# A change to a kernel

A Trainium2 kernel in raw Bass. Each change is traced through the code before it is run; then its result is given, and at the end why.

## The inputs

From the reference program:

~~~python
D_MODEL = 1024
BATCH = 1
SEQ = 256
DEPTH = 2
DEC_BATCH = 8
DEC_SEQ = 1
PAST_LEN = 256
PAGE_SIZE = 128
N_META = 16
N_A_LAYERS = DEPTH // 2
N_B_LAYERS = DEPTH - N_A_LAYERS
A_HEADS = 4
A_DK_TOT = D_MODEL // 2
A_DV_TOT = D_MODEL
A_DK = A_DK_TOT // A_HEADS
A_DV = A_DV_TOT // A_HEADS
A_GATE_RANK = 16
A_GATE_TAU = 16.0
A_CHUNK = 64
A_IN = 2 * A_DK_TOT + 2 * A_DV_TOT + A_GATE_RANK
B_HEADS = 16
B_HD = D_MODEL // B_HEADS
B_QBLOCK = 128
KV_IN = 2 * D_MODEL + B_HEADS
D_FF = ((8 * D_MODEL // 3 + 255) // 256) * 256
EPS = 1e-6
kernel_name = 'gla_fox_yoco_macaron_meta_step'
~~~

The reference program's inputs, by name, type and shape:

~~~text
x_prompt: float32 [1, 256, 1024]
x_sample: float32 [8, 1, 1024]
state_gla: float32 [1, 8, 4, 128, 256]
cache_k: float32 [20, 128, 16, 64]
cache_v: float32 [20, 128, 16, 64]
cache_logf: float32 [20, 128, 16]
page_table: int32 [8, 2]
meta_tokens: float32 [16, 1024]
norm_ffn1: float32 [2, 1024]
ffn1_w_gate: float32 [2, 1024, 2816]
ffn1_w_up: float32 [2, 1024, 2816]
ffn1_w_down: float32 [2, 2816, 1024]
norm_mix: float32 [2, 1024]
norm_ffn2: float32 [2, 1024]
ffn2_w_gate: float32 [2, 1024, 2816]
ffn2_w_up: float32 [2, 1024, 2816]
ffn2_w_down: float32 [2, 2816, 1024]
gla_w_in: float32 [1, 1024, 3088]
gla_w_alpha2: float32 [1, 16, 512]
gla_b_alpha: float32 [1, 512]
gla_g_head: float32 [1, 256]
gla_w_out: float32 [1, 1024, 1024]
kv_norm: float32 [1024]
kv_w_in: float32 [1024, 2064]
kv_b_f: float32 [16]
fox_w_q: float32 [1, 1024, 1024]
fox_w_out: float32 [1, 1024, 1024]
final_norm: float32 [1024]
~~~

## The kernel

This version passes the check below. Parts that the changes do not touch are left out, as marked.

~~~python
import concourse.bass as bass
from concourse import mybir
from contextlib import ExitStack
P = 128
D = 1024
KB = D // P
META, SEQ, SMP = 16, 256, 8
PRM = META + SEQ
TOK = PRM + SMP
FF = 2816
FB = FF // P
UPW = KB * P
DNT = FB // 2
DNW = DNT * P
SLOTS = 4
AH, DV = 4, 256
# ... lines 17 to 22 stand in the diff
SEGS = []
for _name in ("ffn0", "gla", "ffn1", "kv", "ffn2", "fox", "ffn3"):
    if _name.startswith("ffn"):
        SEGS += [(_name + "_up", 2 * FB, KB), (_name + "_down", 2 * KB, DNT)]
# ... lines 27 to 32 left out
CHUNK0, UNIT0, COUNT, TILES, NEXT = {}, {}, {}, {}, {}
_c = _u = 0
for _i, (_name, _n, _t) in enumerate(SEGS):
# ... lines 36 to 38 left out
    _u += _n if _name.endswith(("_up", "_in", "_q")) else 0
MIX0 = {"gla_in": 0, "gla_out": 24, "kv_in": 32, "fox_q": 48, "fox_out": 56}
GAINS = ("ffn0", "gla", "ffn1", "kv", "ffn2", "fox", "ffn3", "final")
GAIN = {n: i for i, n in enumerate(GAINS)}
# ... lines 43 to 69 stand in the diff
            fox += [("s", h + 1, 0), ("s", h + 1, 1)]
        if h < BH // 2:
            fox += [("kt", 2 * h, 0), ("kt", 2 * h, 1), ("pt", h), ("kt", 2 * h + 1, 0), ("kt", 2 * h + 1, 1)]
        elif h == BH // 2:
            fox += [("lf", 0), ("lown", 0), ("pt", h), ("sct", 0)]
        elif h == BH // 2 + 1:
            fox += [("pt", h), ("pdt", 0)]
# ... lines 77 to 84 stand in the diff
    return plan
def build(nc, x_all, up_w, down_w, mix_w, small, level_masks, state_in, cache_k, cache_v, cache_f, table,
          y_out, k_out, v_out, lf_out, state_prompt, state_sample):
    f32, f32r = mybir.dt.float32, mybir.dt.float32r
    i32, bf16 = mybir.dt.int32, mybir.dt.bfloat16
    ALU, ACT = mybir.AluOpType, mybir.ActivationFunctionType
    AX = mybir.AxisListType
    PLAN = misc_plan()
    n_phys = cache_k.shape[0]
    ctx = ExitStack()
    with ctx:
        def sb(name, shape, dt=f32, where=ctx):
            return where.enter_context(nc.sbuf_tensor(name, shape, dt))
        def sem(name):
            return ctx.enter_context(nc.semaphore(name))
# ... lines 100 to 103 left out
        XG = sb("XG", [P, KB, TOK])
        XH = sb("XH", [P, KB, TOK], f32r)
        XL = sb("XL", [P, KB, TOK], f32r)
# ... lines 107 to 115 left out
        Vs = sb("Vs", [SMP, D])
# ... lines 117 to 119 left out
        def part(name):
            return const[:, COL[name][0]:COL[name][1]]
        ident = part("ident")
# ... lines 123 to 125 left out
        with ExitStack() as s:
            HH = sb("HH", [P, FB, TOK], f32r, s)
            HL = sb("HL", [P, FB, TOK], f32r, s)
# ... lines 129 to 132 left out
        with ExitStack() as s:
            QKVR = sb("QKVR", [P, 24, TOK], f32, s)
            BB = sb("BB", [P, AH, TOK], f32, s)
            EE = sb("EE", [P, AH, TOK], f32, s)
            M1 = sb("M1", [P, AH, TOK], f32, s)
            ST = sb("ST", [P, AH * (PRM + 144)], f32, s)
            ST2 = sb("ST2", [META, AH, META], f32, s)
            ela = sb("ela", [P, AH, SMP], f32, s)
            a_s = sb("a_s", [RANK, TOK], f32, s)
        ST0 = ST[:, 0:AH * PRM].rearrange("p (h t) -> p h t", h=AH)
        ST1 = ST[:, AH * PRM:].rearrange("p (h t) -> p h t", h=AH)
        Q, K, V, R = (QKVR[:, 0:4, :], QKVR[:, 4:8, :], QKVR[:, 8:16, :], QKVR[:, 16:24, :])
# ... lines 145 to 155 stand in the diff
            Qf = sb("Qf", [P, KB, TOK], f32, s)
            PP = sb("PP", [P, 2, P + 2 * P + PRM], f32, s)
            PTs = sb("PTs", [P, 2, PRM + 144 + META], f32, s)
            NM = sb("NM", [P, 2, 3], f32, s)
# ... lines 160 to 175 left out
            CB = sb("CB", [3 * 32, PRM], bf16, s)
            pick = sb("pick", [3 * 32, BH], bf16, s)
            ident_b = sb("ident_b", [P, P], bf16, s)
            tri_b = sb("tri_b", [P, P], bf16, s)
        CD = PD
# ... lines 181 to 187 stand in the diff
        hi_ready, lo_ready = sem("hi_ready"), sem("lo_ready")
        chunk_used = sem("chunk_used")
        bank_free = sem("bank_free")
        x_new = sem("x_new")
        ss_ready, rs_ready, rs_sq = sem("ss_ready"), sem("rs_ready"), sem("rs_sq")
# ... lines 193 to 200 stand in the diff
        b_ready, d_ready, e_ready, m_ready, m_used = (sem(n) for n in (
# ... lines 202 to 209 stand in the diff
        rh_in, rh_out = sem("rh_in"), sem("rh_out")
        kvout, lf_in, lf_ready, lf_done = sem("kvout"), sem("lf_in"), sem("lf_ready"), sem("lf_done")
        ones_ready, ela_ready, qb_zero, fo_done = sem("ones_ready"), sem("ela_ready"), sem("qb_zero"), sem("fo_done")
        qb_ready, nm_ready, p_ready, pn_ready = sem("qb_ready"), sem("nm_ready"), sem("p_ready"), sem("pn_ready")
        pt_ready, fo_ready = sem("pt_ready"), sem("fo_ready")
        page_in = [sem(f"page_in{i}") for i in range(PAGES)]
        qk_done = sem("qk_done")
        lfp_in, sc_ready, sd_ready, pd_ready, pe_ready, pv_done = (sem(n) for n in (
            "lfp_in", "sc_ready", "sd_ready", "pd_ready", "pe_ready", "pv_done"))
        po_read, masks_in = sem("po_read"), sem("masks_in")
        tab_in, y_ready, y_done = sem("tab_in"), sem("y_ready"), sem("y_done")
        block = ctx.enter_context(nc.Block())
        def full(eng, key):
            b, n = PLAN[key]
            eng.wait_ge(misc_full[b], n + 1)
            return misc[b]
        def freed(ins, key):
            ins.then_inc(misc_free[PLAN[key][0]], 1)
        def taken(eng, key):
            b, n = PLAN[key]
            eng.wait_ge(misc_free[b], n + 1)
# ... lines 231 to 244 left out
        def _(sp):
            def load_pages():
                n = SMP * NPG
                sp.wait_ge(tab_in, 16)
                sp.wait_ge(x_new, 2 + KB * 4)
                for i in range(2 * n):
                    if i >= PAGES:
# ... lines 252 to 254 left out
                        else:
                            sp.wait_ge(pv_done, (j - n) // NPG + 1)
# ... lines 257 to 259 left out
                    sp.dma_start(PG[i % PAGES][:, :], (cache_k if i < n else cache_v)[page]).then_inc(page_in[i % PAGES], 16)
            sp.dma_start(const[:, :], small).then_inc(const_in, 16)
            sp.dma_start(X[:, :, :], x_all.rearrange("k p t -> p k t")).then_inc(x_in, 16)
            for s in range(SLOTS):
                sp.dma_start(raw[s][:, 0:UPW], up_w[s]).then_inc(raw_in[s], 16)
            for seg, n, tiles in SEGS:
                if tiles == DNT:
                    src, first = down_w, int(seg[3]) * 2 * KB
                elif seg.endswith("_up"):
                    src, first = up_w, int(seg[3]) * 2 * FB
                else:
                    src, first = mix_w, MIX0[seg]
                skip = SLOTS if CHUNK0[seg] == 0 else 0
                if seg == "fox_out":
                    skip = SLOTS
                    for s in range(SLOTS):
                        sp.wait_ge(lo_ready, CHUNK0[seg] + s + 1 - SLOTS)
                        sp.dma_start(raw[s][:, 0:UPW], src[first + s]).then_inc(raw_in[s], 16)
                    load_pages()
                with sp.Fori(0, (n - skip) // SLOTS) as i:
                    for s in range(SLOTS):
                        sp.wait_ge(lo_ready, i * SLOTS + (CHUNK0[seg] + skip + s + 1 - SLOTS))
                        sp.dma_start(raw[s][:, 0:tiles * P],
                                     src[i * SLOTS + (first + skip + s)]).then_inc(raw_in[s], 16)
            sp.wait_ge(y_ready, KB)
            sp.dma_start(y_out.rearrange("k p t -> p k t"), XG[:, :, :]).then_inc(y_done, 16)
            sp.wait_ge(y_done, 16)
        @block.gpsimd
        def _(pool):
            steps = [0]
            def step(ins):
                steps[0] += 1
                ins.then_inc(pool_step, 1)
                pool.wait_ge(pool_step, steps[0])
            pool.dma_start(masks, level_masks).then_inc(masks_in, 16)
            pool.dma_start(tab[:, :], table).then_inc(tab_in, 16)
            nc.gpsimd.memset(ones[:, :], 1.0).then_inc(ones_ready, 1)
            def square_sum(stage):
                for m in range(KB):
# ... lines 299 to 304 left out
                    steps[0] += 1
                    nc.gpsimd.tensor_tensor(SS[:, :], SS[:, :], SQ[:, 0, :], ALU.add).then_inc(pool_step, 1)
                    pool.wait_ge(pool_step, steps[0])
                pool.sem_inc(ss_ready, 1)
# ... lines 309 to 325 stand in the diff
            square_sum(3)
            pool.wait_ge(bank_free, SLOTS + UNIT0["kv_in"] + 16)
            pool.dma_start(k_out.rearrange("k p t -> p k t"), Kf[:, :, :]).then_inc(kvout, 16)
            pool.dma_start(v_out.rearrange("k p t -> p k t"), Vf[:, :, :]).then_inc(kvout, 16)
# ... lines 330 to 332 left out
            step(nc.gpsimd.memset(QB[:, :, :, :], 0.0))
            step(nc.gpsimd.memset(NM[:, :, :], 0.0))
            step(nc.gpsimd.memset(MX[:, :, :], 0.0))
            step(nc.gpsimd.memset(RW[:, :, :], 1.0))
# ... lines 337 to 344 stand in the diff
        @block.scalar
        def _(act):
            steps = [0]
            def step(ins):
                steps[0] += 1
                ins.then_inc(act_step, 1)
                act.wait_ge(act_step, steps[0])
            def split(seg, half, par):
                w = TILES[seg] * P
                for k in range(2):
# ... lines 355 to 358 left out
                    nc.scalar.copy(w_hi[s][:, 0:w], raw[s][:, 0:w]).then_inc(hi_ready, 1)
            def norm_root(n):
                act.wait_ge(rs_sq, n + 1)
                nc.scalar.activation(RS[:, :], rs_tmp[:, :], ACT.Sqrt).then_inc(rs_ready, 1)
            def prep(name, m):
                n = m + KB * GAIN[name]
                act.wait_ge(xg_ready, n + 1)
                nc.scalar.copy(XH[:, bass.ds(m, 1), :].rearrange("p a t -> p (a t)"),
                                     XG[:, bass.ds(m, 1), :].rearrange("p a t -> p (a t)")).then_inc(xh_ready, 1)
# ... lines 368 to 391 left out
            nc.scalar.activation(EE[:, :, :], EE[:, :, :], ACT.Ln, bias=1.0).then_inc(l_ready, 1)
            act.wait_ge(b_ready, 1)
            nc.scalar.activation(ela[:, :, :], M1[:, :, PRM:TOK], ACT.Exp, scale=1.0 / 16).then_inc(ela_ready, 1)
            in_pairs(act, "gla_in", split, lambda g, half, par: None)
            for i in range(3):
                rows = P if i < 2 else META
                for h in range(2):
                    b = full(act, ("vt", i, h))
                    freed(nc.scalar.copy(Vtok[0:rows, i, h * 512:(h + 1) * 512], b[0:rows, :]), ("vt", i, h))
# ... lines 401 to 411 stand in the diff
                freed(nc.scalar.copy(KE[0:rows, i, :], b[0:rows, :]), ("ke", i))
            for g in range(2):
# ... lines 414 to 428 stand in the diff
            norm_root(3)
            in_pairs(act, "kv_in", split, lambda g, half, par: None)
            act.wait_ge(lf_in, 1)
            step(nc.scalar.activation(lt[:, 1, :], lt[:, 0, :], ACT.Abs))
            step(nc.scalar.activation(lt[:, 1, :], lt[:, 1, :], ACT.Exp, scale=-1.0))
            nc.scalar.activation(lt[:, 1, :], lt[:, 1, :], ACT.Ln, bias=1.0).then_inc(l_ready, 1)
            for i in range(3):
                rows = P if i < 2 else META
# ... lines 437 to 491 left out
        def _(dve):
            steps = [0]
            def step(ins):
                steps[0] += 1
                ins.then_inc(dve_step, 1)
                dve.wait_ge(dve_step, steps[0])
# ... lines 498 to 545 left out
            def ffn(n, after, stage):
                f0, seg = n * FB, f"ffn{n}_up"
                def hidden(f, half, par):
# ... lines 549 to 551 left out
                    nc.vector.tensor_tensor(g_s[:, par, :], bank[2 * par][:, 0:TOK], RS[:, :], ALU.mult).then_inc(g_ready, 1)
                    dve.wait_ge(chunk_used, c + 2)
                    nc.vector.tensor_tensor(u_s[:, par, :], bank[2 * par + 1][:, 0:TOK], RS[:, :],
                                            ALU.mult).then_inc(bank_free, 2)
                    dve.wait_ge(bank_free, u + (SLOTS + 2))
                    dve.wait_ge(sil_ready, f + (f0 + 1))
                    nc.vector.tensor_tensor(h_s[:, par, :], sil[:, par, :], u_s[:, par, :], ALU.mult).then_inc(h_ready, 1)
                    dve.wait_ge(hh_ready, f + (f0 + 1))
                    nc.vector.tensor_tensor(block_of(HL, f), h_s[:, par, :], block_of(HH, f).bitcast(f32),
                                            ALU.subtract).then_inc(hid_ready, 1)
# ... lines 562 to 564 left out
            dve.sem_inc(bank_free, SLOTS)
            dve.sem_inc(x_new, 2)
# ... lines 567 to 586 left out
            dve.sem_inc(b_ready, 1)
# ... lines 588 to 592 left out
            freed(nc.vector.tensor_tensor(ST1[:, :, 0:P], b[:, :].rearrange("p (h t) -> p h t", h=AH),
                                          ident.unsqueeze(1).to_broadcast([P, AH, P]), ALU.mult), ("lv", 0, 1))
            b = full(dve, ("lv", 0, 2))
            freed(nc.vector.tensor_tensor(ST2[:, :, :], b[0:META, 0:AH * META].rearrange("p (h t) -> p h t", h=AH),
# ... lines 597 to 689 stand in the diff
            freed(ins, ("f", 0))
            dve.wait_ge(misc_free[PLAN[("f", 0)][0]], PLAN[("f", 0)][1] + 1)
            nc.vector.tensor_scalar(lt[:, 0, :], lt[:, 2, :], part("bf")[0:BH, :], None, ALU.add).then_inc(lf_in, 1)
            dve.wait_ge(l_ready, 2)
            step(nc.vector.tensor_scalar(lt[:, 0, :], lt[:, 0, :], 0.0, None, ALU.min))
            step(nc.vector.tensor_tensor(LG[:, :], lt[:, 0, :], lt[:, 1, :], ALU.subtract))
            nc.vector.tensor_tensor_scan(CC[:, :], ones[0:BH, :], LG[:, 0:PRM], 0.0, ALU.mult, ALU.add).then_inc(lf_ready, 1)
# ... lines 697 to 701 left out
            dve.wait_ge(bank_free, SLOTS + UNIT0["fox_q"] + KB)
# ... lines 703 to 705 left out
            for k in range(3):
                rows = CB[32 * k:32 * k + BH, :]
# ... lines 708 to 711 left out
            nc.vector.tensor_copy(pick[:, :], part("pick")[0:96, :])
            nc.vector.tensor_copy(ident_b[:, :], ident)
            nc.vector.tensor_copy(tri_b[:, :], part("tri")).then_inc(qb_ready, 1)
# ... lines 715 to 717 left out
            def maxima(h):
# ... lines 719 to 724 left out
                nc.vector.tensor_scalar(NM[:, q, 0:2], MX[:, q, 0:2], -(HD ** -0.5), None, ALU.mult).then_inc(nm_ready, 1)
                b = full(dve, ("s", h, 1))
                step(nc.vector.reduce_max(MX[0:META, q, 2:3], b[0:META, 0:PRM], AX.X))
                nc.vector.tensor_scalar(NM[0:META, q, 2:3], MX[0:META, q, 2:3], -(HD ** -0.5), None,
                                        ALU.mult).then_inc(nm_ready, 1)
# ... lines 730 to 734 left out
            def sampled_scores_out():
                dve.wait_ge(qk_done, SMP * NPG + 1)
                nc.vector.tensor_copy(SC[:, :, :, :].rearrange("p g n h -> p (g n h)"), held[:, 0:2 * P])
                nc.vector.tensor_copy(SO[:, :], held[0:SMP, 2 * P:3 * P]).then_inc(sc_ready, 1)
# ... lines 739 to 741 left out
                freed(nc.vector.tensor_tensor(own_t[:, 0, :], b[:, 0:SMP], part("own"), ALU.mult), ("lown", 0))
# ... lines 743 to 748 left out
                step(nc.vector.tensor_tensor(own_t[:, 1, :], b[:, 2 * P:2 * P + SMP], part("own"), ALU.mult))
# ... lines 750 to 756 left out
            def sampled_probs():
# ... lines 758 to 760 left out
                nc.vector.tensor_scalar(PM[:, :], part("own"), PD[:, 2 * P:2 * P + 1], None, ALU.mult).then_inc(pe_ready, 1)
# ... lines 762 to 766 left out
            for h in range(BH):
# ... lines 768 to 780 left out
                nc.vector.tensor_scalar(PP[0:META, q, 3 * P:], PP[0:META, q, 3 * P:], RW[0:META, q, 2:3], None,
                                        ALU.mult).then_inc(pn_ready, 1)
# ... lines 783 to 788 left out
                if q:
                    dve.wait_ge(fo_done, h + 1)
                    nc.vector.tensor_copy(XG[:, h // 2, 0:PRM], bank[2 + h // 2 % 2][:, 0:PRM]).then_inc(po_read, 1)
            dve.wait_ge(pv_done, SMP)
            ov = held[:, 0:KB * SMP * 2].rearrange("p (k n e) -> p k n e", k=KB, e=2)
            for e in range(2):
# ... lines 795 to 801 stand in the diff
            norm_square(5)
            dve.wait_ge(rs_ready, 6)
            ffn(3, "final", 6)
            norm_square(6)
            dve.wait_ge(rs_ready, 7)
            for m in range(KB):
                nc.vector.scalar_tensor_tensor(XG[:, m, :], X[:, m, :], gain[:, 7 * KB + m:7 * KB + m + 1], RS[:, :],
                                               ALU.mult, ALU.mult).then_inc(y_ready, 1)
        @block.tensor
        def _(pe):
            mm = nc.tensor.matmul
            def empty(key):
                b, n = PLAN[key]
                if n:
                    pe.wait_ge(misc_free[b], n)
                return misc[b]
            def filled(ins, key):
                ins.then_inc(misc_full[PLAN[key][0]], 1)
# ... lines 820 to 826 left out
            def project(seg, act_hi, act_lo, stage=None):
                with pe.Fori(0, COUNT[seg] // SLOTS) as i:
                    for s in range(SLOTS):
                        pe.wait_ge(lo_ready, i * SLOTS + (CHUNK0[seg] + s + 1))
                        if stage:
                            pe.wait_ge(x_new, i * SLOTS + (KB * (stage - 1) + s + 1))
                        else:
                            pe.wait_ge(bank_free, i * SLOTS + (UNIT0[seg] + s + 1))
                        products(bank[s][:, 0:TOK], s, act_hi, act_lo, 0, KB, True, True).then_inc(chunk_used, 1)
            def down(n, stage):
                seg = f"ffn{n}_down"
                pe.wait_ge(hid_ready, FB * (n + 1))
                with pe.Fori(0, COUNT[seg] // SLOTS) as i:
                    for s in range(SLOTS):
                        u = s // 2
                        pe.wait_ge(lo_ready, i * SLOTS + (CHUNK0[seg] + s + 1))
# ... lines 843 to 846 left out
            def stat(n):
# ... lines 848 to 850 left out
            pe.sem_inc(chunk_used, SLOTS)
# ... lines 852 to 867 left out
            pe.wait_ge(bank_free, SLOTS + UNIT0["gla_in"] + 24)
            def token_major(src, names):
                for i in range(3):
                    rows = P if i < 2 else META
# ... lines 872 to 881 left out
            token_major(V, ("vt", "vs"))
            b = empty(("ks", 0))
            for k in range(AH):
# ... lines 885 to 891 stand in the diff
                    r = META if i == 2 else P
                    b = empty(("lv", l, i))
                    for h in range(AH):
                        ins = mm(b[0:r, h * r:(h + 1) * r], left[:, h, i * P:i * P + r], right[:, h, i * P:i * P + r],
                                 start=True, stop=True)
                    filled(ins, ("lv", l, i))
# ... lines 898 to 910 stand in the diff
            for i in range(3):
# ... lines 912 to 918 stand in the diff
                b = empty(("sp", g))
                for h in (2 * g, 2 * g + 1):
                    for i in range(3):
# ... lines 922 to 926 left out
            for o in range(KB):
                h = o // 2
                v = slice(o * P, (o + 1) * P)
                b = empty(("o", o))
# ... lines 931 to 956 stand in the diff
            project("ffn1_up", XH, XL)
            down(1, 3)
            stat(3)
# ... lines 960 to 965 left out
            pe.wait_ge(bank_free, SLOTS + UNIT0["kv_in"] + 16)
# ... lines 967 to 974 left out
            def scores(h):
                r = slice(HD * (h % 2), HD * (h % 2 + 1))
                for i in range(3):
                    rows = P if i < 2 else META
                    keys = min((i + 1) * P, PRM)
# ... lines 980 to 995 left out
            def page_scores(i):
# ... lines 997 to 999 left out
                for j in range(KB):
                    at = g * P + n * BH + 2 * j
# ... lines 1002 to 1027 left out
            def page_values(n):
                first = SMP * NPG + n * NPG
# ... lines 1030 to 1040 left out
            for h in range(BH):
# ... lines 1042 to 1075 left out
                mm(out[:, 0:PRM], Vtok[:, 0, v], PTs[:, q, 0:PRM], start=True, stop=False)
                mm(out[:, P:PRM], Vtok[:, 1, v], PTs[:, q, PRM:PRM + 144], start=False, stop=False)
                mm(out[:, 2 * P:PRM], Vtok[0:META, 2, v], PTs[0:META, q, PRM + 144:PRM + 144 + META],
                   start=False, stop=True).then_inc(fo_done, 1)
# ... lines 1080 to 1086 stand in the diff
            project("ffn3_up", XH, XL)
            down(3, 6)
            stat(6)
def constants():
    import numpy as np
    s, t = np.arange(P)[:, None], np.arange(P)[None, :]
    eye = (s == t).astype(np.float32)
    own = (np.arange(P)[:, None] // BH == np.arange(SMP)[None, :]).astype(np.float32)
    rep = np.zeros((P, P), np.float32)
    rep[:BH] = (np.arange(BH)[:, None] == np.arange(P)[None, :] % BH)
# ... lines 1097 to 1103 stand in the diff
    import concourse.bacc as bacc
    from concourse.bass_utils import run_bass_kernel_spmd
    a = {k: np.asarray(v) for k, v in inputs.items()}
    f32 = np.float32
# ... lines 1108 to 1121 left out
    const, masks = constants()
# ... lines 1123 to 1132 left out
    for name, (lo, hi) in COL.items():
# ... lines 1134 to 1149 left out
    def rows(name):
# ... lines 1151 to 1156 left out
~~~

## The check

Each version is built for the chip and then run in the instruction-level simulator with its race detector on. The run must end, and the outputs must be finite and agree with the reference within bounds. A version can fail by a data race, a semaphore race, a deadlock, NaN or inf, wrong values, a read of memory that it has not written, or a refusal by the build. The simulator fills memory that was never written with NaN and refuses most reads of bytes that still belong to an earlier tile. The race detector takes semaphore waits and drains, with what follows from them, as order. Queue order serves between TensorE's matmuls and transposes, except in the row-tile case below; on another engine it does not order a compute instruction's write after an earlier compute instruction's read, whatever the distance. It also counts as data races, when nothing orders them, two engines on one PSUM bank and 32-partition quadrant, reads included; two matmuls from different row tiles of one tiling mode into one bank and quadrant; and two Pool instructions in which different Q7 cores both read or both write the same 16 partitions, the cores being counted from each operand's start partition. A wait on an engine's compute instruction covers its earlier compute instructions. Most reads of SBUF or PSUM bytes last written under another tensor's name are refused, padding included.

## Change 1, to the kernel above

~~~diff
--- before.py
+++ after.py
@@ -17,6 +17,7 @@
 BH, HD = 16, 64
 RANK = 16
 PAGE, NPG = 128, 2
+GSLOTS = 4
 PAGES = 6
 EPS = 1e-6
 LEVELS = [1, 2, 4, 8, 16, 32, 64]
@@ -43,27 +44,30 @@
 STAGE = {"ffn0": 0, "gla": 1, "ffn1": 2, "kv": 3, "ffn2": 3, "fox": 4, "ffn3": 5, "final": 6}
 COL = {}
 _at = 0
-for _n, _w in (("ident", P), ("mean_d", P), ("mean_dv", P), ("tri", P), ("own", SMP), ("rep", P), ("pick", BH),
+for _n, _w in (("ident", P), ("mean_d", P), ("mean_dv", P), ("tri", P), ("own", SMP), ("sel", SMP), ("rep", P), ("pick", BH),
                ("gain", 8 * KB), ("ghead", 2), ("balpha", AH), ("bf", 1), ("walpha2", 4 * P),
                ("wa", KB * RANK), ("wf", KB * BH)):
     COL[_n] = (_at, _at + _w)
     _at += _w
 NCOL = _at
 def misc_plan():
-    keys = [("stat", 0), ("stat", 1)] + [("a", 0)] + [("z", h) for h in range(AH)]
-    keys += [("vt", i, h) for i in range(3) for h in range(2)]
-    keys += [("vs", 0), ("vs", 1), ("ks", 0)]
-    keys += [("lv", 0, 0), ("lv", 0, 1), ("lv", 0, 2)]
-    for l in LEVELS:
-        keys += [("lv", l, i) for i in range(3 if l <= 8 else 2)]
-    keys += [("lv", 128, 0), ("lv", 256, 0)]
-    keys += [("ke", i) for i in range(3)] + [("sp", 0), ("sp", 1)]
-    keys += [("o", b) for b in range(KB)]
-    keys += [("kv", n, g) for n in range(SMP) for g in range(2)]
-    keys += [("hn", h) for h in range(AH)]
-    keys += [("stat", 2), ("stat", 3), ("f", 0)]
-    keys += [("fvt", i, h) for i in range(3) for h in range(2)] + [("fvs", 0), ("fvs", 1)]
-    keys += [("stat", 4)]
+    first = [("stat", 0), ("stat", 1), ("a", 0)] + [("z", h) for h in range(AH)]
+    gla = [("vt", i, h) for i in range(3) for h in range(2)] + [("vs", 0), ("vs", 1), ("ks", 0)]
+    for l in [0] + LEVELS:
+        gla += [("lv", l, i) for i in range(3 if l <= 8 else 2)]
+    gla += [("lv", 128, 0), ("lv", 256, 0)]
+    gla += [("ke", i) for i in range(3)] + [("sp", 0), ("sp", 1)]
+    gla += [("o", b) for b in range(KB)]
+    gla += [("kv", 0, 0), ("kv", 0, 1)]
+    for n in range(SMP):
+        if n + 1 < SMP:
+            gla += [("kv", n + 1, 0), ("kv", n + 1, 1)]
+        if 1 <= n <= AH:
+            gla += [("hn", n - 1)]
+    gla += [("hns", 0)]
+    middle = [("stat", 2), ("stat", 3), ("f", 0)]
+    middle += [("fvt", i, h) for i in range(3) for h in range(2)] + [("fvs", 0), ("fvs", 1)]
+    middle += [("stat", 4)]
     fox = [("s", 0, 0), ("s", 0, 1)]
     for h in range(BH):
         if h + 1 < BH:
@@ -77,8 +81,8 @@
         else:
             fox += [("pt", h)]
     last = [("stat", 5), ("stat", 6)]
-    count, plan = [0] * 5, {}
-    for part, ring in ((keys, 3), (fox, 5), (last, 3)):
+    count, plan = [0] * 7, {}
+    for part, ring in ((first, 3), (gla, 7), (middle, 3), (fox, 5), (last, 3)):
         for i, k in enumerate(part):
             plan[k] = (i % ring, count[i % ring])
             count[i % ring] += 1
@@ -145,11 +149,13 @@
         KE = V.rearrange("p a t -> p (a t)")[:, 0:3 * AH * P].rearrange("p (i n) -> p i n", i=3)
         SPS = M1[:, :, 0:DV]
         spare = KVf[:, :, :].rearrange("p k t -> p (k t)")
-        S0 = spare[:, 0:2 * AH * DV].rearrange("p (i h v) -> p i h v", i=2, h=AH)
-        KM = spare[0:SMP, 2048:2048 + 2 * AH * P].rearrange("p (i n) -> p i n", i=2)
-        Ks = spare[0:SMP, 3072:3072 + AH * P]
+        S0 = spare[:, 0:GSLOTS * AH * DV].rearrange("p (i h v) -> p i h v", i=GSLOTS, h=AH)
         masks = spare[:, 3584:3584 + len(LEVELS) * P].rearrange("p (l t) -> p l t", l=len(LEVELS))
+        EEs, M1s = (EE, XG[:, 4:8, :]), (M1, XG[:, 0:4, :])
         O = XG
+        flat = lambda t: t[:, :, :].rearrange("p k t -> p (k t)")
+        V3, K3 = flat(XH)[0:96, 0:AH * DV], flat(XH)[0:96, AH * DV:AH * DV + AH * P]
+        KM = flat(XL)[0:96, 0:2 * AH * P].rearrange("p (i n) -> p i n", i=2)
         OSQ = QKVR[:, 0:KB, :]
         RH = BB
         with ExitStack() as s:
@@ -181,7 +187,7 @@
         lt = Qf[0:BH, 0:3, :]
         C8, part_f = PP[0:BH, 0, 0:PRM], PP[0:BH, 1, 0:PRM]
         bank = [ctx.enter_context(nc.psum_tensor(f"bank{i}", [P, 512], f32)) for i in range(4)]
-        misc = [ctx.enter_context(nc.psum_tensor(f"misc{i}", [P, 512], f32)) for i in range(3)] + bank[0:2]
+        misc = [ctx.enter_context(nc.psum_tensor(f"misc{i}", [P, 512], f32)) for i in range(3)] + bank
         held = ctx.enter_context(nc.psum_tensor("held", [P, 512], f32))
         raw_in = [sem(f"raw_in{s}") for s in range(SLOTS)]
         x_in, const_in = sem("x_in"), sem("const_in")
@@ -193,8 +199,8 @@
         xg_ready, xh_ready, xl_ready = sem("xg_ready"), sem("xh_ready"), sem("xl_ready")
         g_ready, sil_ready, h_ready = sem("g_ready"), sem("sil_ready"), sem("h_ready")
         hh_ready, hid_ready = sem("hh_ready"), sem("hid_ready")
-        misc_full = [sem(f"misc_full{i}") for i in range(5)]
-        misc_free = [sem(f"misc_free{i}") for i in range(5)]
+        misc_full = [sem(f"misc_full{i}") for i in range(7)]
+        misc_free = [sem(f"misc_free{i}") for i in range(7)]
         held_full = sem("held_full")
         pool_step, dve_step, act_step = sem("pool_step"), sem("dve_step"), sem("act_step")
         a_ready, z_ready, l_ready = sem("a_ready"), sem("z_ready"), sem("l_ready")
@@ -202,8 +208,9 @@
             "b_ready", "d_ready", "e_ready", "m_ready", "m_used"))
         tok_ready, st_ready = sem("tok_ready"), sem("st_ready")
         ke_ready, sp_ready, sp_out = sem("ke_ready"), sem("sp_ready"), sem("sp_out")
-        s_in = [sem("s_in0"), sem("s_in1")]
-        s_out = [sem("s_out0"), sem("s_out1")]
+        s_in = [sem(f"s_in{i}") for i in range(GSLOTS)]
+        s_out = [sem(f"s_out{i}") for i in range(GSLOTS)]
+        zero3, hi3, all3 = sem("zero3"), sem("hi3"), sem("all3")
         km_ready, s_ready, s_used = sem("km_ready"), sem("s_ready"), sem("s_used")
         o_ready, osq_ready, sr_ready = sem("o_ready"), sem("osq_ready"), sem("sr_ready")
         of_ready, oh_ready, ol_ready = sem("of_ready"), sem("oh_ready"), sem("ol_ready")
@@ -309,17 +316,27 @@
             pool.wait_ge(x_in, 16)
             square_sum(0)
             square_sum(1)
+            def load_state(n):
+                i = n % GSLOTS
+                if n == GSLOTS - 1:
+                    taken(pool, ("lv", LEVELS[-1], 1))
+                if n >= GSLOTS:
+                    pool.wait_ge(s_used, n - GSLOTS + 1)
+                    pool.wait_ge(s_out[i], 16 * (n // GSLOTS))
+                pool.dma_start(S0[:, i, :, :], state_in[n].rearrange("h d v -> d h v")).then_inc(s_in[i], 16)
             def store_state(n):
                 taken(pool, ("kv", n, 1))
-                pool.dma_start(state_sample[n].rearrange("h d v -> d h v"), S0[:, n % 2, :, :]).then_inc(s_out[n % 2], 16)
+                pool.dma_start(state_sample[n].rearrange("h d v -> d h v"),
+                               S0[:, n % GSLOTS, :, :]).then_inc(s_out[n % GSLOTS], 16)
+            for n in range(GSLOTS - 1):
+                load_state(n)
+            pool.wait_ge(bank_free, SLOTS + UNIT0["gla_in"] + 24)
+            nc.gpsimd.memset(flat(XH)[0:96, 0:AH * (DV + P)], 0.0).then_inc(zero3, 1)
+            load_state(GSLOTS - 1)
             for n in range(SMP):
-                if n >= 2:
-                    store_state(n - 2)
-                    pool.wait_ge(s_used, n - 1)
-                    pool.wait_ge(s_out[n % 2], 16 * (n // 2))
-                pool.dma_start(S0[:, n % 2, :, :], state_in[n].rearrange("h d v -> d h v")).then_inc(s_in[n % 2], 16)
-            store_state(SMP - 2)
-            store_state(SMP - 1)
+                store_state(n)
+                if 1 <= n and n - 1 + GSLOTS < SMP:
+                    load_state(n - 1 + GSLOTS)
             taken(pool, ("sp", 1))
             pool.dma_start(state_prompt.rearrange("h d v -> d h v"), SPS).then_inc(sp_out, 16)
             square_sum(2)
@@ -337,8 +354,8 @@
             pool.sem_inc(qb_zero, 1)
             square_sum(5)
             square_sum(6)
-            for o in range(2):
-                pool.wait_ge(s_out[o], 16 * SMP // 2)
+            for i in range(GSLOTS):
+                pool.wait_ge(s_out[i], 16 * SMP // GSLOTS)
             pool.wait_ge(sp_out, 16)
             pool.wait_ge(kvout, 32)
             pool.wait_ge(lf_done, 16)
@@ -401,11 +418,17 @@
             for h in range(2):
                 b = full(act, ("vs", h))
                 freed(nc.scalar.copy(Vs[:, h * 512:(h + 1) * 512], b[0:SMP, :]), ("vs", h))
+            act.wait_ge(zero3, 1)
+            taken(act, ("vs", 1))
+            for at in (0, 64):
+                nc.scalar.copy(V3[at:at + SMP, :], Vs[:, :])
             b = full(act, ("ks", 0))
-            freed(nc.scalar.copy(Ks[:, :], b[0:SMP, :]), ("ks", 0))
+            nc.scalar.copy(K3[0:SMP, :], b[0:SMP, :])
+            nc.scalar.copy(K3[32:32 + SMP, :], b[0:SMP, :]).then_inc(hi3, 1)
             for l in range(len(LEVELS) + 3):
                 act.wait_ge(d_ready, l + 1)
-                nc.scalar.activation(EE[:, :, 0:PRM], EE[:, :, 0:PRM], ACT.Exp, scale=1.0 / 16).then_inc(e_ready, 1)
+                e = EEs[l % 2][:, :, 0:PRM]
+                nc.scalar.activation(e, e, ACT.Exp, scale=1.0 / 16).then_inc(e_ready, 1)
             for i in range(3):
                 rows = P if i < 2 else META
                 b = full(act, ("ke", i))
@@ -414,15 +437,18 @@
                 b = full(act, ("sp", g))
                 freed(nc.scalar.copy(SPS[:, 2 * g:2 * g + 2, :], b[:, :].rearrange("p (h v) -> p h v", h=2)), ("sp", g))
             act.wait_ge(o_ready, 1)
-            nc.scalar.activation(OSQ, O[:, :, :], ACT.Square).then_inc(osq_ready, 1)
+            nc.scalar.activation(OSQ[:, :, 0:PRM], O[:, :, 0:PRM], ACT.Square).then_inc(osq_ready, 1)
             nc.scalar.activation(R, R, ACT.Silu).then_inc(sr_ready, 1)
-            act.wait_ge(rh_in, 1)
-            nc.scalar.activation(RH[:, :, :], RH[:, :, :], ACT.Sqrt).then_inc(rh_out, 1)
+            for h in range(AH):
+                act.wait_ge(rh_in, h + 1)
+                nc.scalar.activation(RH[:, h, 0:PRM], RH[:, h, 0:PRM], ACT.Sqrt).then_inc(rh_out, 1)
+            act.wait_ge(o_ready, 2)
+            nc.scalar.activation(OSQ[:, :, PRM:TOK], O[:, :, PRM:TOK], ACT.Square).then_inc(osq_ready, 1)
+            act.wait_ge(rh_in, AH + 1)
+            nc.scalar.activation(RH[:, :, PRM:TOK], RH[:, :, PRM:TOK], ACT.Sqrt).then_inc(rh_out, 1)
             act.wait_ge(of_ready, 1)
-            act.wait_ge(s_out[0], 16 * SMP // 2)
-            act.wait_ge(s_out[1], 16 * SMP // 2)
-            act.wait_ge(sp_out, 16)
-            nc.scalar.copy(HH[:, 0:KB, :], XG[:, :, :]).then_inc(oh_ready, 1)
+            for m in range(0, KB, 2):
+                nc.scalar.copy(HH[:, m:m + 2, :], XG[:, m:m + 2, :]).then_inc(oh_ready, 1)
             in_pairs(act, "gla_out", split, lambda g, half, par: [prep("ffn1", 2 * g + k) for k in range(2)])
             norm_root(2)
             ffn(1)
@@ -597,93 +623,137 @@
                                           ident[0:META, 0:META].unsqueeze(1).to_broadcast([META, AH, META]),
                                           ALU.mult), ("lv", 0, 2))
             dve.wait_ge(masks_in, 16)
-            for li, l in enumerate(LEVELS + [128, 256]):
+            levels = LEVELS + [128, 256]
+            def sides(l):
                 if l == 256:
-                    lo_ = lambda t: t[:, :, 0:256]
-                    hi_ = lambda t: t[:, :, 256:PRM]
-                    ref = BB[:, :, 255:256]
-                    lshape, rshape = [P, AH, 256], [P, AH, META]
-                else:
-                    n = (PRM if l <= 8 else 256) // (2 * l)
-                    view = lambda t: t[:, :, 0:2 * l * n].rearrange("p h (n l) -> p h n l", l=2 * l)
-                    lo_ = lambda t: view(t)[:, :, :, 0:l]
-                    hi_ = lambda t: view(t)[:, :, :, l:2 * l]
-                    ref = view(BB)[:, :, :, l - 1:l]
-                    lshape = rshape = [P, AH, n, l]
-                if li:
-                    dve.wait_ge(m_ready, li)
-                nc.vector.tensor_tensor(lo_(EE), ref.to_broadcast(lshape), lo_(BB), ALU.subtract)
-                ins = nc.vector.tensor_tensor(hi_(EE), hi_(BB), ref.to_broadcast(rshape), ALU.subtract)
-                ins.then_inc(d_ready, 1)
-                dve.wait_ge(e_ready, li + 1)
-                nc.vector.tensor_tensor(lo_(M1), lo_(EE), lo_(K), ALU.mult)
-                nc.vector.tensor_tensor(hi_(M1), hi_(EE), hi_(Q), ALU.mult).then_inc(m_ready, 1)
+                    return lambda t: t[:, :, 0:256], lambda t: t[:, :, 256:PRM], BB[:, :, 255:256]
+                n = (PRM if l <= 8 else 256) // (2 * l)
+                view = lambda t: t[:, :, 0:2 * l * n].rearrange("p h (n l) -> p h n l", l=2 * l)
+                return lambda t: view(t)[:, :, :, 0:l], lambda t: view(t)[:, :, :, l:2 * l], view(BB)[:, :, :, l - 1:l]
+            def exponents(j):
+                e = EEs[j % 2]
+                if j >= 2:
+                    dve.wait_ge(m_ready, j - 1)
+                if j == len(levels):
+                    nc.vector.tensor_tensor(e[:, :, 0:PRM], BB[:, :, PRM - 1:PRM].to_broadcast([P, AH, PRM]), BB[:, :, 0:PRM],
+                                            ALU.subtract).then_inc(d_ready, 1)
+                    return
+                left, right, ref = sides(levels[j])
+                nc.vector.tensor_tensor(left(e), ref.to_broadcast(list(left(e).shape)), left(BB), ALU.subtract)
+                nc.vector.tensor_tensor(right(e), right(BB), ref.to_broadcast(list(right(e).shape)),
+                                        ALU.subtract).then_inc(d_ready, 1)
+            def decayed(j):
+                e, m = EEs[j % 2], M1s[j % 2]
+                dve.wait_ge(e_ready, j + 1)
+                if j == len(levels):
+                    nc.vector.tensor_tensor(m[:, :, 0:PRM], e[:, :, 0:PRM], K[:, :, 0:PRM], ALU.mult).then_inc(m_ready, 1)
+                    return
+                left, right, _ = sides(levels[j])
+                nc.vector.tensor_tensor(left(m), left(e), left(K), ALU.mult)
+                nc.vector.tensor_tensor(right(m), right(e), right(Q), ALU.mult).then_inc(m_ready, 1)
+            def level_scores(j):
+                l = levels[j]
+                heads_of = lambda b, lo, hi: b[:, lo:hi].rearrange("p (h t) -> p h t", h=AH)
                 if l < 128:
                     for i, S in enumerate((ST0, ST1, ST2)[0:3 if l <= 8 else 2]):
                         b = full(dve, ("lv", l, i))
                         r = META if i == 2 else P
                         freed(nc.vector.copy_predicated(
-                            S[:, :, 0:r], masks[0:r, li, 0:r].bitcast(i32).unsqueeze(1).to_broadcast([r, AH, r]),
+                            S[:, :, 0:r], masks[0:r, j, 0:r].bitcast(i32).unsqueeze(1).to_broadcast([r, AH, r]),
                             b[0:r, 0:AH * r].rearrange("p (h t) -> p h t", h=AH)), ("lv", l, i))
                 elif l == 128:
                     b = full(dve, ("lv", 128, 0))
-                    freed(nc.vector.tensor_copy(ST0[:, :, P:256], b[:, :].rearrange("p (h t) -> p h t", h=AH)), ("lv", 128, 0))
+                    freed(nc.vector.tensor_copy(ST0[:, :, P:256], heads_of(b, 0, AH * P)), ("lv", 128, 0))
                 else:
                     b = full(dve, ("lv", 256, 0))
-                    nc.vector.tensor_copy(ST0[:, :, 256:PRM], b[:, 0:64].rearrange("p (h t) -> p h t", h=AH))
-                    freed(nc.vector.tensor_copy(ST1[:, :, P:144], b[:, 64:128].rearrange("p (h t) -> p h t", h=AH)), ("lv", 256, 0))
-            dve.wait_ge(m_ready, len(LEVELS) + 2)
-            nc.vector.tensor_tensor(EE[:, :, 0:PRM], BB[:, :, PRM - 1:PRM].to_broadcast([P, AH, PRM]), BB[:, :, 0:PRM],
-                                    ALU.subtract).then_inc(d_ready, 1)
-            dve.wait_ge(e_ready, len(LEVELS) + 3)
-            nc.vector.tensor_tensor(M1[:, :, 0:PRM], EE[:, :, 0:PRM], K[:, :, 0:PRM], ALU.mult).then_inc(m_ready, 1)
+                    nc.vector.tensor_copy(ST0[:, :, 256:PRM], heads_of(b, 0, 64))
+                    freed(nc.vector.tensor_copy(ST1[:, :, P:144], heads_of(b, 64, 128)), ("lv", 256, 0))
+            exponents(0)
+            for j in range(len(levels) + 1):
+                if j < len(levels):
+                    exponents(j + 1)
+                decayed(j)
+                if j == 1:
+                    dve.wait_ge(hi3, 1)
+                    nc.vector.tensor_tensor(V3[32:32 + SMP, :], Vs[:, :], V3[0:SMP, :].bitcast(f32), ALU.subtract)
+                    b = full(dve, ("ks", 0))
+                    freed(nc.vector.tensor_tensor(K3[64:64 + SMP, :], b[0:SMP, :], K3[0:SMP, :].bitcast(f32),
+                                                  ALU.subtract), ("ks", 0))
+                if j:
+                    level_scores(j - 1)
             for o in range(KB):
                 b = full(dve, ("o", o))
                 freed(nc.vector.tensor_scalar(O[:, o, 0:PRM], b[:, 0:PRM], P ** -0.5, None, ALU.mult), ("o", o))
+            taken(dve, ("o", KB - 1))
+            dve.sem_inc(o_ready, 1)
+            heads = lambda t: t.rearrange("p (h j) t -> p h j t", j=2)
+            def mask_key(n):
+                if n >= 2:
+                    full(dve, ("kv", n - 2, 1))
+                nc.vector.tensor_scalar(KM[:, n % 2, :], K3[:, :].bitcast(f32), part("sel")[0:96, n:n + 1], None,
+                                        ALU.mult).then_inc(km_ready, 1)
+            def head_mean(h):
+                b = full(dve, ("hn", h))
+                freed(nc.vector.tensor_scalar(RH[:, h, 0:PRM], b[:, 0:PRM], EPS, None, ALU.add), ("hn", h))
+                taken(dve, ("hn", h))
+                nc.vector.reciprocal(RH[:, h, 0:PRM], RH[:, h, 0:PRM]).then_inc(rh_in, 1)
+            def head_out(h):
+                dve.wait_ge(rh_out, h + 1)
+                for j in range(2):
+                    step(nc.vector.tensor_tensor(O[:, 2 * h + j, 0:PRM], O[:, 2 * h + j, 0:PRM], RH[:, h, 0:PRM], ALU.mult))
+                    nc.vector.scalar_tensor_tensor(O[:, 2 * h + j, 0:PRM], O[:, 2 * h + j, 0:PRM], part("ghead")[:, j:j + 1],
+                                                   R[:, 2 * h + j, 0:PRM], ALU.mult, ALU.mult)
             dve.wait_ge(ela_ready, 1)
-            dve.wait_ge(misc_free[PLAN[("ks", 0)][0]], PLAN[("ks", 0)][1] + 1)
+            taken(dve, ("ks", 0))
+            mask_key(0)
+            mask_key(1)
             for n in range(SMP):
-                if n >= 2:
-                    dve.wait_ge(misc_full[PLAN[("kv", n - 2, 1)][0]], PLAN[("kv", n - 2, 1)][1] + 1)
-                nc.vector.tensor_scalar(KM[:, n % 2, :], Ks[:, :], ident[0:SMP, n:n + 1], None, ALU.mult).then_inc(km_ready, 1)
-                dve.wait_ge(s_in[n % 2], 16 * (n // 2 + 1))
+                if 2 <= n <= AH + 1:
+                    head_mean(n - 2)
+                i = n % GSLOTS
+                dve.wait_ge(s_in[i], 16 * (n // GSLOTS + 1))
                 for g in range(2):
                     b = full(dve, ("kv", n, g))
                     for k in range(2):
                         h = 2 * g + k
-                        ins = nc.vector.scalar_tensor_tensor(S0[:, n % 2, h, :], S0[:, n % 2, h, :], ela[:, h, n:n + 1],
+                        ins = nc.vector.scalar_tensor_tensor(S0[:, i, h, :], S0[:, i, h, :], ela[:, h, n:n + 1],
                                                              b[:, k * DV:(k + 1) * DV], ALU.mult, ALU.add)
                     freed(ins, ("kv", n, g))
+                if n + 2 < SMP:
+                    mask_key(n + 2)
+                if n == 2:
+                    dve.wait_ge(sr_ready, 1)
+                if 2 <= n <= AH + 1:
+                    head_out(n - 2)
             dve.wait_ge(s_used, SMP)
             nc.vector.tensor_scalar(O[:, :, PRM:TOK], held[:, 0:KB * SMP].rearrange("p (b n) -> p b n", b=KB),
                                     P ** -0.5, None, ALU.mult).then_inc(o_ready, 1)
-            for h in range(AH):
-                b = full(dve, ("hn", h))
-                freed(nc.vector.tensor_scalar(RH[:, h, :], b[:, 0:TOK], EPS, None, ALU.add), ("hn", h))
-            last = ("hn", AH - 1)
-            dve.wait_ge(misc_free[PLAN[last][0]], PLAN[last][1] + 1)
-            nc.vector.reciprocal(RH[:, :, :], RH[:, :, :]).then_inc(rh_in, 1)
-            dve.wait_ge(rh_out, 1)
-            dve.wait_ge(sr_ready, 1)
-            heads = lambda t: t.rearrange("p (h j) t -> p h j t", j=2)
+            b = full(dve, ("hns", 0))
+            freed(nc.vector.tensor_scalar(RH[:, :, PRM:TOK], b[:, 0:AH * SMP].rearrange("p (h n) -> p h n", h=AH), EPS, None,
+                                          ALU.add), ("hns", 0))
+            taken(dve, ("hns", 0))
+            nc.vector.reciprocal(RH[:, :, PRM:TOK], RH[:, :, PRM:TOK]).then_inc(rh_in, 1)
+            dve.wait_ge(rh_out, AH + 1)
             for j in range(2):
-                step(nc.vector.tensor_tensor(heads(O[:, :, :])[:, :, j, :], heads(O[:, :, :])[:, :, j, :], RH[:, :, :], ALU.mult))
-            for j in range(2):
-                ins = nc.vector.scalar_tensor_tensor(heads(O[:, :, :])[:, :, j, :], heads(O[:, :, :])[:, :, j, :],
-                                                     part("ghead")[:, j:j + 1], heads(R)[:, :, j, :], ALU.mult, ALU.mult)
-            ins.then_inc(of_ready, 1)
-            dve.wait_ge(s_out[0], 16 * SMP // 2)
-            dve.wait_ge(s_out[1], 16 * SMP // 2)
-            dve.wait_ge(sp_out, 16)
-            dve.wait_ge(oh_ready, 1)
-            nc.vector.tensor_tensor(HL[:, 0:KB, :], XG[:, :, :], HH[:, 0:KB, :].bitcast(f32), ALU.subtract).then_inc(ol_ready, 1)
+                own = heads(O[:, :, PRM:TOK])[:, :, j, :]
+                step(nc.vector.tensor_tensor(own, own, RH[:, :, PRM:TOK], ALU.mult))
+                step(nc.vector.scalar_tensor_tensor(own, own, part("ghead")[:, j:j + 1], heads(R)[:, :, j, PRM:TOK],
+                                                    ALU.mult, ALU.mult))
+            dve.sem_inc(of_ready, 1)
+            for m in range(0, KB, 2):
+                dve.wait_ge(oh_ready, m // 2 + 1)
+                nc.vector.tensor_tensor(HL[:, m:m + 2, :], XG[:, m:m + 2, :], HH[:, m:m + 2, :].bitcast(f32),
+                                        ALU.subtract).then_inc(ol_ready, 1)
             in_pairs(dve, "gla_out", split, lambda g, half, par: [
                 residual("gla_out", 2, 1.0, "ffn1", 2 * g + k, 2 * par + k) for k in range(2)])
             norm_square(2)
             dve.wait_ge(rs_ready, 3)
+            dve.wait_ge(sp_out, 16)
             ffn(1, "kv", 3)
             norm_square(3)
             dve.wait_ge(rs_ready, 4)
+            for i in range(GSLOTS):
+                dve.wait_ge(s_out[i], 16 * SMP // GSLOTS)
             in_pairs(dve, "kv_in", split, scaled("kv_in", KVf))
             b = full(dve, ("f", 0))
             ins = nc.vector.tensor_tensor(lt[:, 2, :], b[0:BH, 0:TOK], RS[0:BH, :], ALU.mult)
@@ -795,7 +865,7 @@
                 r = slice(HD * e, HD * (e + 1))
                 ins = nc.vector.tensor_copy(XG[r, :, PRM:TOK], ov[r, :, :, e])
                 (ins.then_inc(of_ready, 1) if e else None)
-            dve.wait_ge(oh_ready, 2)
+            dve.wait_ge(oh_ready, KB // 2 + 1)
             nc.vector.tensor_tensor(HL[:, 0:KB, :], XG[:, :, :], HH[:, 0:KB, :].bitcast(f32), ALU.subtract).then_inc(ol_ready, 1)
             in_pairs(dve, "fox_out", split, lambda g, half, par: [
                 residual("fox_out", 5, 1.0, "ffn3", 2 * g + k, 2 * par + k) for k in range(2)])
@@ -885,7 +955,8 @@
                 ins = nc.tensor.transpose(b[0:SMP, k * P:(k + 1) * P], K[:, k, PRM:TOK], ident)
             filled(ins, ("ks", 0))
             for li, l in enumerate([0] + LEVELS):
-                left, right = (M1, M1) if l else (K, Q)
+                m = M1s[(li - 1) % 2]
+                left, right = (m, m) if l else (K, Q)
                 if l:
                     pe.wait_ge(m_ready, li)
                 for i in range(3 if l <= 8 else 2):
@@ -898,13 +969,13 @@
             pe.wait_ge(m_ready, len(LEVELS) + 1)
             b = empty(("lv", 128, 0))
             for h in range(AH):
-                ins = mm(b[:, h * P:(h + 1) * P], M1[:, h, 0:P], M1[:, h, P:256], start=True, stop=True)
+                ins = mm(b[:, h * P:(h + 1) * P], M1s[1][:, h, 0:P], M1s[1][:, h, P:256], start=True, stop=True)
             filled(ins, ("lv", 128, 0))
             pe.wait_ge(m_ready, len(LEVELS) + 2)
             b = empty(("lv", 256, 0))
             for i in range(2):
                 for h in range(AH):
-                    ins = mm(b[:, i * 64 + h * META:i * 64 + (h + 1) * META], M1[:, h, i * P:(i + 1) * P], M1[:, h, 256:PRM],
+                    ins = mm(b[:, i * 64 + h * META:i * 64 + (h + 1) * META], M1s[0][:, h, i * P:(i + 1) * P], M1s[0][:, h, 256:PRM],
                              start=True, stop=True)
             filled(ins, ("lv", 256, 0))
             pe.wait_ge(m_ready, len(LEVELS) + 3)
@@ -912,7 +983,7 @@
                 rows = P if i < 2 else META
                 b = empty(("ke", i))
                 for h in range(AH):
-                    ins = nc.tensor.transpose(b[0:rows, h * P:(h + 1) * P], M1[:, h, i * P:i * P + rows], ident)
+                    ins = nc.tensor.transpose(b[0:rows, h * P:(h + 1) * P], M1s[1][:, h, i * P:i * P + rows], ident)
                 filled(ins, ("ke", i))
             pe.wait_ge(misc_free[PLAN[("ke", 2)][0]], PLAN[("ke", 2)][1] + 1)
             for g in range(2):
@@ -931,26 +1002,38 @@
                 mm(b[:, 0:PRM], Vtok[:, 0, v], ST0[:, h, :], start=True, stop=False)
                 mm(b[:, P:PRM], Vtok[:, 1, v], ST1[:, h, :], start=False, stop=False)
                 filled(mm(b[:, 2 * P:PRM], Vtok[0:META, 2, v], ST2[:, h, :], start=False, stop=True), ("o", o))
-            for n in range(SMP):
+            def outer(n):
                 pe.wait_ge(km_ready, n + 1)
                 for g in range(2):
                     b = empty(("kv", n, g))
                     for h in (2 * g, 2 * g + 1):
                         ins = mm(b[:, (h % 2) * DV:(h % 2 + 1) * DV], KM[:, n % 2, h * P:(h + 1) * P],
-                                 Vs[:, h * DV:(h + 1) * DV], start=True, stop=True)
+                                 V3[:, h * DV:(h + 1) * DV], start=True, stop=True)
                     filled(ins, ("kv", n, g))
+            outer(0)
+            for n in range(SMP):
+                if n + 1 < SMP:
+                    outer(n + 1)
+                if 1 <= n <= AH:
+                    h = n - 1
+                    pe.wait_ge(osq_ready, 1)
+                    b = empty(("hn", h))
+                    mm(b[:, 0:PRM], part("mean_dv"), OSQ[:, 2 * h, 0:PRM], start=True, stop=False)
+                    filled(mm(b[:, 0:PRM], part("mean_dv"), OSQ[:, 2 * h + 1, 0:PRM], start=False, stop=True), ("hn", h))
                 taken(pe, ("kv", n, 1))
                 for o in range(KB):
                     h = o // 2
-                    ins = mm(held[:, o * SMP + n:o * SMP + n + 1], S0[:, n % 2, h, (o % 2) * P:(o % 2 + 1) * P],
+                    ins = mm(held[:, o * SMP + n:o * SMP + n + 1], S0[:, n % GSLOTS, h, (o % 2) * P:(o % 2 + 1) * P],
                              Q[:, h, PRM + n:PRM + n + 1], start=True, stop=True)
                 ins.then_inc(s_used, 1)
-            pe.wait_ge(osq_ready, 1)
+            pe.wait_ge(osq_ready, 2)
+            b = empty(("hns", 0))
             for h in range(AH):
-                b = empty(("hn", h))
-                mm(b[:, 0:TOK], part("mean_dv"), OSQ[:, 2 * h, :], start=True, stop=False)
-                filled(mm(b[:, 0:TOK], part("mean_dv"), OSQ[:, 2 * h + 1, :], start=False, stop=True), ("hn", h))
-            pe.wait_ge(ol_ready, 1)
+                out = b[:, h * SMP:(h + 1) * SMP]
+                mm(out, part("mean_dv"), OSQ[:, 2 * h, PRM:TOK], start=True, stop=False)
+                ins = mm(out, part("mean_dv"), OSQ[:, 2 * h + 1, PRM:TOK], start=False, stop=True)
+            filled(ins, ("hns", 0))
+            pe.wait_ge(ol_ready, KB // 2)
             project("gla_out", HH, HL, 2)
             stat(2)
             pe.wait_ge(xl_ready, KB * 3)
@@ -1080,7 +1163,7 @@
             taken(pe, ("pdt", 0))
             page_values(SMP - 2)
             page_values(SMP - 1)
-            pe.wait_ge(ol_ready, 2)
+            pe.wait_ge(ol_ready, KB // 2 + 1)
             project("fox_out", HH, HL, 5)
             stat(5)
             pe.wait_ge(xl_ready, KB * 7)
@@ -1097,7 +1180,7 @@
     tri = np.where(t > s, np.float32(-1e30), np.float32(0))
     masks = np.stack([(s // (2 * l) == t // (2 * l)) & (s % (2 * l) < l) & (t % (2 * l) >= l) for l in LEVELS], 1)
     return {"ident": eye, "mean_d": np.full((P, P), 1.0 / D, np.float32), "mean_dv": np.full((P, P), 1.0 / DV, np.float32),
-            "tri": tri, "own": own, "rep": rep,
+            "tri": tri, "own": own, "sel": (np.arange(96)[:, None] % 32 == np.arange(SMP)[None, :]).astype(np.float32), "rep": rep,
             "pick": (np.arange(96)[:, None] % 32 == np.arange(BH)[None, :]).astype(np.float32)}, masks.astype(np.float32)
 def kernel(**inputs):
     import numpy as np
~~~

### Trace

1. Hunks, in order.
- GSLOTS = 4; const column group "sel" (8 columns).
- `misc_plan`: parts first(3), gla(7), middle(3), fox(5), last(3); new key `("hns", 0)`.
- S0 takes 4 slots of KVf; KM, K3, V3 move into XL/XH; EEs/M1s alternate between EE/M1 and XG halves.
- misc becomes 3 + 4 banks; `misc_full`, `misc_free`, `s_in`, `s_out` grow; zero3, hi3, all3 are new.
- Pool: `load_state`/`store_state`, memset of XH.
- ACT: hi copies, alternating exps, OSQ/RH in pieces, HH copy in four parts.
- DVE: pipelined levels, lo parts, per-head norm, moved s_out/sp_out waits.
- DVE/PE fox thresholds: 5.
- PE: M1s, `outer(n)`, hn inside the loop, hns.
- constants: sel, 96 rows.

2. Plan order. gla indices: vt 0-5, vs 6-7, ks 8, lv0 9-11, lv1 12-14, lv2 15-17, lv4 18-20, lv8 21-23, lv16 24-25, lv32 26-27, lv64 28-29, lv128 30, lv256 31, ke 32-34, sp 35-36, o 37-44, kv0 45-46, kv1 47-48, kv2 49-50, hn0 51, kv3 52-53, hn1 54, kv4 55-56, hn2 57, kv5 58-59, hn3 60, kv6 61-62, kv7 63-64, hns 65. PE emits `outer(0)`, then per n `outer(n + 1)` and hn(n-1) for n = 1..4, then hns: the same order. The first use of bank[0..3] as misc follows `pe.wait_ge(bank_free, SLOTS + UNIT0["gla_in"] + 24)`. gla_out writes them again after ol_ready 4, behind the DVE's last free of hns.

3. Can the ring of 7 deadlock? lv2 (15) needs ks freed. DVE does that at j == 1, after hi3. hi3 needs ACT's copies, which need zero3; Pool gets there after bank_free and three unconditional loads. ACT has freed vt and vs before waiting. kv3 (52, 53) needs kv0 freed; kv5 (58, 59) needs hn0 and kv3,0, which DVE frees at n = 2 and 3; kv7 (63, 64) needs kv4,1 and hn2, freed at n = 4. DVE n = 2 needs hn0, which PE fills at its n = 1, and `sr_ready`, which ACT gives without needing DVE further. No cycle.

4. Level pipeline. Buffer parity: level 64 is j = 6 (M1s[0]); 128 is j = 7, `M1s[1]`; 256 is j = 8, `M1s[0]`; ke is j = 9, `M1s[1]`. PE's `(li - 1) % 2` gives the same. ACT uses `EEs[l % 2]` for 10 trips. `exponents(j)` waits m_ready j-1, which is decayed(j-2), the last reader of that EE. `decayed(j)` overwrites M1s[j % 2]; level j-2's PE reads ended at `full` in level_scores(j-2), run in trip j-1. For j = 9 that is level 128, scored in trip 8. Closed.

5. Stale tail: j = 5 and 7 write only columns 0:256 of XG's half, while ACT exponentiates 0:272. j = 1 and 3 wrote all 272, so the tail is finite and stays bounded. Neither product reads it until j = 9 writes the whole row.

6. ST writes. Level j's `copy_predicated` into ST0 comes after level j-1's on the same DVE. Does anything order them? full(lv2,0) follows decayed(1), issued before level_scores(0), and its bank was freed by ks, also earlier. So no semaphore orders these two writes; only the DVE queue does. Exponents, a decayed pair and other copies stand between. The stated exclusion for queue order is a write after a read, and this is a write after a write with no read of ST0 by DVE, unless copy_predicated counts its destination as read. A risk remains here, not a shown fault.

7. PE reads ST in the o loop. m_ready 10 no longer covers level_scores(8), which now follows decayed(9). o0 (37) reuses the bank of lv128 (30), so the ring does not cover lv256 either. The lines between the sp matmul header and `for o` are left out; a wait on lv256 may stand there. The printed lines do not decide this.

8. O over XG. DVE writes O after `full(("o", o))`; PE reached that after the ke transposes of M1s[1] and m_ready 10, so reads of both XG halves are over. ACT's square waits o_ready 1, sent after `taken(dve, ("o", KB - 1))`. It writes only 0:PRM of QKVR 0:8, leaving Q's sample columns for PE's `Q[:, h, PRM + n...]`. `head_out` rewrites O only after hn, which follows osq_ready. The second square waits o_ready 2, after s_used 8.

9. Three-part product. V3 rows 0 and 64 are hi, row 32 lo; K3 rows 0 and 32 hi, row 64 lo: hi·hi + hi·lo + lo·hi. The rest of the 96 rows is zero by Pool's memset, ordered zero3 → ACT → hi3 → DVE → km_ready → PE. `sel` picks row 32a+n. Both DVE subtractions take SBUF inputs from quadrant 0; outputs start at 32 and 64. Vs is read by ACT after `taken(act, ("vs", 1))`. ks's PSUM is read by ACT, then by DVE only after hi3, so no bank conflict. The float32r memset on Pool is the one form whose acceptance no printed line proves; the Trainium skill does not say.

10. Is XH free at the memset? gla_in's 24 results are evacuated. PE's a matmul precedes that projection. XL likewise for KM. KM slot reuse: mask_key(n) waits full(kv n-2, 1).

11. States. Slots 0-2 end at 3072, short of masks at 3584. Slot 3 covers 3072:4096 and waits `taken(pool, ("lv", LEVELS[-1], 1))`, the last mask reader. load(4) waits s_used 1 and s_out[0] 16; load(7), at n = 4, waits s_used 4 and s_out[3] 16. DVE at n = 4 waits s_in[0] 32. Final s_out is 32 per slot.

12. Moved waits. By the printed allocations HH starts with QKVR; HL begins at word 6160, and its first 8 rows end at 8400, under M1's 8960. So SPS is untouched until ffn(1), where DVE waits sp_out; ffn(1)'s HH ends at 6160. KVf is rewritten after DVE's s_out waits. HL's first rows fall on R[6:8] and BB, whose DVE reads are covered by the final `step`s.

13. Norm counts: rh_in and rh_out reach 4, then 5. reciprocal follows `taken` on its own add. hns packs four completed groups in disjoint columns, one after another; by the Trainium skill's PSUM page a later first flag clears bits, not finished data. oh_ready and ol_ready reach 4, then 5 in fox, matching the new thresholds.

14. Weighing. The riskiest access is PE's read of ST after lv256, which only a left-out line can close; next come the DVE-only order of the ST copies and the float32r memset. All banks, counts and aliases that the printed lines show close, the 96-row operands by the zero3/hi3/km_ready chain. The forecast is a pass, with a data race as the chief alternative.

Verdict before the run: it passes the check (chance of passing: 69 in 100).

### Result

The version was refused by the build.

~~~text
AssertionError: memset: ap has dtype dt.float32r, which MEMSET cannot write (the compiler back end fails NEFF generation with NCC_IXCG864, an ISA check); memset a float32 bitcast of the access pattern instead, ap.bitcast(dt.float32), which fills it with the constant's float32 bits (a float32r matmul truncates the low 12 mantissa bits of whatever the tile holds)
  line 1231, in kernel: build(nc, *args)
  line 294, in build: @block.gpsimd
  line 334, in _: nc.gpsimd.memset(flat(XH)[0:96, 0:AH * (DV + P)], 0.0).then_inc(zero3, 1)
~~~

## Trying a fix

Step 9 left open whether the float32r memset is accepted, and the build now answers it. The message refuses a MEMSET whose access pattern has dtype float32r. `XH` is allocated as f32r, `flat(XH)` only rearranges it, and the slice `[0:96, 0:AH * (DV + P)]` keeps the dtype, so the added Pool line that increments `zero3` asks for exactly that form. A repair can write the same 96 partitions and 4 * (256 + 128) = 1536 columns through a float32 view. Bitcasting at this one line is right because `V3` and `K3` must stay f32r for the copies and for the product, and zero has the same bits in both dtypes. The other printed memsets name no tile allocated as f32r on a printed line, and they stand in the version that passed.

~~~diff
--- before.py
+++ after.py
@@ -332,5 +332,5 @@
                 load_state(n)
             pool.wait_ge(bank_free, SLOTS + UNIT0["gla_in"] + 24)
-            nc.gpsimd.memset(flat(XH)[0:96, 0:AH * (DV + P)], 0.0).then_inc(zero3, 1)
+            nc.gpsimd.memset(flat(XH)[0:96, 0:AH * (DV + P)].bitcast(f32), 0.0).then_inc(zero3, 1)
             load_state(GSLOTS - 1)
             for n in range(SMP):
~~~

The float32 view has the same bytes and element count, so the memset becomes legal while `zero3` and every later wait stay as they are. The patch adds no count and no space. The refusal stopped the build before any simulation, so a second fault may show: `m_ready` 10 now precedes `level_scores(8)`, and PE's read of `ST0` in the o loop is ordered after it only if a left-out line waits. A pass is somewhat more likely than that race. Chance of passing: 64 in 100.

The patched version failed with a data race.

~~~text
RaceCondition: Single-core race (core 0)
WRITE(ST) without proper synchronization with prior op WRITE(ST) which is DVE instruction #269, but this WRITE is only synchronized with DVE instructions through #268.
Prior Instruction I-3256 : DVE CopyPredicated wait:S[misc_full5]>=2 out=[dt.float32@ST_set:[[1664, 128], [272, 4], [1, 128]]] in=[dt.int32@KVf_set+3584:[[4480, 128], [0, 4], [1, 128]], dt.float32@bank2_set:[[512, 128], [1, 512]]]  update:S[misc_free5]++1
Current Instruction I-3268 : DVE CopyPredicated wait:S[misc_full1]>=5 out=[dt.float32@ST_set:[[1664, 128], [272, 4], [1, 128]]] in=[dt.int32@KVf_set+3712:[[4480, 128], [0, 4], [1, 128]], dt.float32@misc1_set:[[512, 128], [1, 512]]]  update:S[misc_free1]++1
~~~

### A second try, on top of the first

The memset refusal is gone, and a race that it hid now shows. misc5 at `>=2` is `("lv", 1, 0)`, plan index 12; misc1 at `>=5` is `("lv", 2, 0)`, index 15. Both copy into `ST0`. Trip 2 runs `exponents(3)`, which waits `m_ready` 2 from `decayed(1)`, issued before `level_scores(0)`; the bank of index 15 was freed by `ks`, again earlier. That matches an order reaching #268 while the first copy is #269. Change 1 moved each level's scores behind the next level's products, so `m_ready` no longer follows them. Each copy has to wait for the same tile's previous copy; `misc_free` already signals it. The same slip reaches PE: `m_ready` 10 now precedes the 256 copies that the o loop reads, so a wait belongs there too, whatever left-out lines hold.

~~~diff
--- before.py
+++ after.py
@@ -657,4 +657,6 @@
                 if l < 128:
                     for i, S in enumerate((ST0, ST1, ST2)[0:3 if l <= 8 else 2]):
+                        if j:
+                            taken(dve, ("lv", levels[j - 1], i))
                         b = full(dve, ("lv", l, i))
                         r = META if i == 2 else P
@@ -996,4 +998,5 @@
                 filled(ins, ("sp", g))
             taken(pe, ("lv", 256, 0))
+            taken(pe, ("lv", 256, 0))
             for o in range(KB):
                 h = o // 2
~~~

Every copy into `ST0`, `ST1` or `ST2` now follows the completion of the previous level's copy into that tile, and PE reads them only after the last copies. Both waits name increments of instructions already issued or free to proceed, so no cycle arises, and later increments on those banks follow through PE's `empty`. The remaining risk is another hidden race in the state loop or in the reused XG and XH halves, or a value error. Chance of passing: 77 in 100.

The patched version passed the check.

The run confirms both causes: the bitcast and the level waits cure them for the check; the patched version was not run on a chip. "Every copy into `ST0`, `ST1` or `ST2`" is too wide: the waits stand under `if l < 128` and `if j`. Level 1 is ordered by `m_ready` 1; 128 and 256 write other columns. The try's "The same slip reaches PE" is false: the line just above PE's added wait in the diff is the same `taken(pe, ("lv", 256, 0))`, so the read was already ordered and the added line is surplus. As to "so `m_ready` no longer follows them": before the change, too, the `m_ready` that DVE itself waited for at the start of the next level came before this level's copies. Between neighbouring levels the order came through `e_ready`, and the `d_ready` increment behind that wait is now issued before the earlier level's copies. The level overlap stays.

## Why change 1 failed

Two rules decide the case. The first comes from the build's message: MEMSET cannot write float32r. Before the change Pool cleared no view of `XH`; ACT copies and DVE subtractions write float32r tiles, and they are not memsets. The constant 0.0 has all-zero float32 bits, so the bitcast clears the same bytes as intended.

The second comes from the check: the race detector takes semaphore waits and drains as order, and among compute instructions queue order serves only between TensorE's matmuls and transposes, except in the row-tile case. Two DVE writes to the same bytes therefore need a wait or a drain between them. Before the change each level's copies were issued before the next level's products, and the level after that waited `m_ready` for those products, or for later ones, before its own copies; between neighbouring levels the wait on `e_ready` followed a `d_ready` increment issued after the earlier copies.

On a chip. The build refuses this version, so no program exists and nothing reaches a chip.

The trace in hindsight. Step 9 reached the memset but left it open: "The float32r memset on Pool is the one form whose acceptance no printed line proves". Step 14 then ranked it last. The printed code shows the new memset on a tensor declared `f32r` with no bitcast, while DVE's reads of the same new views carry `.bitcast(f32)`.

Step 6 found the second fault and stopped short: "So no semaphore orders these two writes; only the DVE queue does." It then called this "a risk", because the exclusion it cited names a write after a read. The check's own wording lists what counts as order, and DVE queue order is not in that list for a write after a write. The run of the first try reported just these two writes as a race.

Step 7's question about PE's read of the ST tiles is closed by the second try's diff, whose unchanged line `taken(pe, ("lv", 256, 0))` stands just before the o loop. Step 14 was therefore wrong to rank that read as the riskiest access.

Step 12 is incomplete: by the printed allocations `HL`'s first 8 rows, words 6160 to 8400, also fall on words 7840 to 8400, which are the first half of `EE`.

To carry over. When a change adds a memset on a view of an existing tensor, follow the view back through its slices and rearranges to the declared dtype; MEMSET cannot write a float32r view, and a bitcast to float32, as the build's message proposes, cures it. When a change reorders a pipeline on one engine other than TensorE, find for each pair of accesses to the same bytes, at least one of them a write, the semaphore wait or drain that still orders them.
